# A change to a kernel

A Trainium2 kernel in Tile. Each change is traced through the code before it is run; then its result is given, and at the end why.

## The inputs

From the reference program:

~~~python
D_MODEL = 1024
BATCH = 1
SEQ = 1024
DEPTH = 2
DEC_BATCH = 8
DEC_SEQ = 8
PAST_LEN = 512
PAGE_SIZE = 128
N_META = 16
N_A_LAYERS = DEPTH // 2
N_B_LAYERS = DEPTH - N_A_LAYERS
H_A = 8
DK_A = D_MODEL // (2 * H_A)
DV_A = D_MODEL // H_A
CHUNK_A = 64
GATE_CAP = 15.0
H_B = 16
DH_B = D_MODEL // H_B
Q_BLOCK = 128
D_FF = -(-8 * D_MODEL // (3 * 256)) * 256
EPS = 1e-6
kernel_name = 'fox_mlstm_yoco_step'
_drawn_inputs = setup_inputs
def setup_inputs(seed: int = 0) -> dict:
    key = jax.random.key(seed)
    ks = jax.random.split(key, 32)
    f32 = jnp.float32
    n_pages = PAST_LEN // PAGE_SIZE
    n_phys = (DEC_BATCH * n_pages * 5) // 4
    HK, HV, HD = H_A * DK_A, H_A * DV_A, H_B * DH_B
    def nrm(k, shape, scale=1.0):
        return jax.random.normal(k, shape, f32) * scale
    def gain(k, shape):
        return 1.0 + 0.05 * jax.random.normal(k, shape, f32)
    page_table = jax.random.permutation(ks[8], n_phys)[:DEC_BATCH * n_pages].reshape(DEC_BATCH, n_pages).astype(jnp.int32)
    return {
        'x_prompt': nrm(ks[0], (BATCH, SEQ, D_MODEL)),
        'x_sample': nrm(ks[1], (DEC_BATCH, DEC_SEQ, D_MODEL)),
        'state_C': nrm(ks[2], (N_A_LAYERS, DEC_BATCH, H_A, DK_A, DV_A), 0.5),
        'state_n': nrm(ks[3], (N_A_LAYERS, DEC_BATCH, H_A, DK_A), 0.5),
        'state_m': nrm(ks[4], (N_A_LAYERS, DEC_BATCH, H_A)),
        'cache_k': nrm(ks[5], (n_phys, PAGE_SIZE, H_B, DH_B)),
        'cache_v': nrm(ks[6], (n_phys, PAGE_SIZE, H_B, DH_B)),
        'cache_logf': jax.nn.log_sigmoid(3.0 + nrm(ks[7], (n_phys, PAGE_SIZE, H_B))),
        'page_table': page_table,
        'meta_tokens': nrm(ks[9], (N_META, D_MODEL)),
        'norm_a': gain(ks[10], (N_A_LAYERS, D_MODEL)),
        'w_in_a': nrm(ks[11], (N_A_LAYERS, D_MODEL, 2 * HK + 2 * HV + 2 * H_A), D_MODEL ** -0.5),
        'b_ig_a': nrm(ks[12], (N_A_LAYERS, H_A), 0.5),
        'b_fg_a': 3.0 + nrm(ks[13], (N_A_LAYERS, H_A), 0.5),
        'mh_norm_a': gain(ks[14], (N_A_LAYERS, H_A, DV_A)),
        'w_out_a': nrm(ks[15], (N_A_LAYERS, HV, D_MODEL), HV ** -0.5),
        'norm_kv': gain(ks[16], (D_MODEL,)),
        'w_kvf': nrm(ks[17], (D_MODEL, 2 * HD + H_B), D_MODEL ** -0.5),
        'b_fg_b': 3.0 + nrm(ks[18], (H_B,), 0.5),
        'k_norm_b': gain(ks[19], (DH_B,)),
        'norm_b': gain(ks[20], (N_B_LAYERS, D_MODEL)),
        'w_qo_b': nrm(ks[21], (N_B_LAYERS, D_MODEL, HD + D_MODEL), D_MODEL ** -0.5),
        'q_norm_b': gain(ks[22], (N_B_LAYERS, DH_B)),
        'w_out_b': nrm(ks[23], (N_B_LAYERS, HD, D_MODEL), HD ** -0.5),
        'norm_ffn': gain(ks[24], (DEPTH, D_MODEL)),
        'w_gate_up': nrm(ks[25], (DEPTH, D_MODEL, 2 * D_FF), D_MODEL ** -0.5),
        'w_down': nrm(ks[26], (DEPTH, D_FF, D_MODEL), D_FF ** -0.5),
        'norm_final': gain(ks[27], (D_MODEL,)),
    }
def setup_inputs(seed=0):
    import zlib
    import numpy as np
    out = dict(_drawn_inputs(seed))
    spreads = {}
    factors = {'cache_logf': 2.945, 'norm_b': 8.0, 'q_norm_b': 8.0}
    for name, (base, spread) in spreads.items():
        noise = np.random.default_rng([zlib.crc32(name.encode()), seed]).standard_normal(out[name].shape)
        drawn = base * np.exp(spread * noise) if base else spread * noise
        out[name] = __import__('jax').numpy.asarray(drawn.astype(out[name].dtype))
    for name, factor in factors.items():
        out[name] = (out[name] * factor).astype(out[name].dtype)
    return out
~~~

## The kernel

This version passes the check below. Parts that the changes do not touch are left out, as marked.

~~~python
from contextlib import ExitStack
import concourse.bass as bass
import concourse.tile as tile
from concourse import mybir
from concourse.masks import make_identity
F32 = mybir.dt.float32
F32R = mybir.dt.float32r
I32 = mybir.dt.int32
AF = mybir.ActivationFunctionType
ALU = mybir.AluOpType
AX = mybir.AxisListType
PSUM = bass.MemoryType.PSUM
DRAM = bass.MemoryType.DRAM
P = 128
D = 1024
KT = D // P
NB, NQ = 8, 8
NS = NB * NQ
NM = 16
SEQ = 1024
T0 = NS + NM
T = T0 + SEQ
NP = NM + SEQ
TT = [(0, T0)] + [(T0 + P * i, T0 + P * (i + 1)) for i in range(SEQ // P)]
NT = len(TT)
GRP = [(0, 1, 2), (3, 4, 5), (6, 7, 8)]
TS = [(TT[g[0]][0], TT[g[-1]][1]) for g in GRP]
SL = max(b - a for a, b in TS)
HA, DK, DV = 8, 64, 128
HB, DH = 16, 64
DFF = 2816
NF = DFF // P
PAGE, NPG = 128, 4
# ... lines 34 to 39 left out
LOW = (7, 8, 9, 6)
# ... lines 41 to 47 left out
PURE = (15, 2, 11, 0)
class PairWeights:
# ... lines 50 to 53 left out
    def raw(self, x, f, k, n=1):
# ... lines 55 to 89 left out
    def split(self, x, g):
# ... lines 91 to 97 left out
        for r, n, _ in runs:
            src = self.source(x, r, n)
# ... lines 100 to 102 left out
class Mix:
    def __init__(self, net, H, g, pp):
        self.net, self.nc, self.H, self.g, self.pp = net, net.nc, H, g, pp
# ... lines 106 to 108 left out
    def add(self, o, a, b, pool=False):
# ... lines 110 to 112 left out
    def cast(self, r, src, sign=1.0):
# ... lines 114 to 117 left out
    def rest(self, r, src, sign=1.0):
        hi, lo = self.X[r]
# ... lines 120 to 127 left out
        ps = self.pp.tile([P, 512], F32, name=net.uid("nps"), tag="n")
# ... lines 129 to 142 left out
        self.nc.scalar.activation(y, y, AF.Copy, scale=self.net.gain[:, self.g + m : self.g + m + 1])
# ... lines 144 to 203 left out
class Net:
# ... lines 205 to 207 left out
    def pool(self, name, bufs=1, **kw):
        if kw.get("space") is not DRAM:
            kw.setdefault("reuse_waits", "tile")
        return self.tc.tile_pool(name=name, bufs=bufs, **kw)
    def uid(self, s):
        self.n += 1
        return f"{s}_{self.n}"
    def mm3(self, ps, sh, sl, mh, ml, first, last):
        mm = self.nc.tensor.matmul
        mm(ps, sh, mh, start=first, stop=False)
        mm(ps, sh, ml, start=False, stop=False)
        mm(ps, sl, mh, start=False, stop=last)
    def consts(self):
# ... lines 221 to 224 left out
        self.ident = c.tile([P, P], F32, name="ident")
# ... lines 226 to 247 left out
    def load_w(self, pieces, g=None, nk=KT, keep=None, later=None):
        nc = self.nc
        n = sum(p.shape[1] for p in pieces)
        new = lambda pool, nm, dt, bufs: pool.tile([P, max(nk * n, self.wmin)], dt, name=self.uid(nm), tag=nm, bufs=bufs)[
            :, : nk * n].rearrange("p (k n) -> p k n", k=nk)
        if self.slots:
            x = self.slot
            cut = lambda t: t[:, : nk * n].rearrange("p (k n) -> p k n", k=nk)
            raw = cut(self.slots[x % 2])
            self.slot += 1
        else:
            raw = new(self.wp, "wraw", F32, self.wbufs[0])
        if self.slots and not keep:
            hi, lo = (cut(self.slots[y]) for y in (2 + x % 4, LOW[x % 4]))
        else:
            pool, bufs = (keep, 1) if keep else (self.wp, self.wbufs[1])
            hi, lo = (new(pool, nm, F32R, bufs) for nm in ("whi", "wlo"))
# ... lines 265 to 318 left out
    def tm_proj(self, pieces, g, pp, tag, bufs, evac, then=None, halves=None, only=None):
        n = sum(p.shape[1] for p in pieces)
        halves = halves or [self.tm_half(pieces, g, z) for z in range(2)]
        for i, (t0, t1) in enumerate(TT):
# ... lines 323 to 335 left out
        t0, t1 = TS[t]
# ... lines 337 to 345 left out
    def norm_x(self, H, t, g, sp, pp, inplace=False, psum=False):
        nc = self.nc
        t0, t1 = TS[t]
        n = t1 - t0
        ps = pp.tile([P, 512], F32, name=self.uid("nps"), tag="n")
# ... lines 351 to 410 left out
    def mlp(self, H, w, l, heads=None, cb=None, early=None):
# ... lines 412 to 418 left out
        with self.pool(self.uid("nsp")) as sp, self.pool(self.uid("npp"), bufs=2, space=PSUM) as pn:
# ... lines 420 to 447 left out
            with ExitStack() as c:
# ... lines 449 to 458 left out
                first = ExitStack()
                first.enter_context(self.tc.manual_schedule(engines={E.PE, E.SP, *([E.DVE] if heads else [])}))
                for m in range(len(ws), KT):
                    cut = lambda a: a[:, : KT * P].rearrange("p (k n) -> p k n", k=KT)
                    if cb:
                        raw = cut(slots[m % 3 - 1]) if m % 3 else wp.tile([P, KT, P], F32, name=self.uid("woraw"), tag="raw", bufs=1)
                    else:
                        raw = cut(slots[1 - m % 2])
# ... lines 467 to 575 left out
def load_x(self, sq, split):
    nc, I = self.nc, self.I
    with self.pool("lx", bufs=2) as lp, self.pool("lxp", bufs=2, space=PSUM) as pp:
# ... lines 579 to 609 left out
        for i, (t0, t1) in enumerate(TT):
# ... lines 611 to 619 left out
            hs = lp.tile([P, KT, P], F32, name="hs")
# ... lines 621 to 662 left out
def phase_a(self, vt):
# ... lines 664 to 670 left out
    with ExitStack() as c3:
# ... lines 672 to 683 left out
        st = c3.enter_context(self.pool("stA", bufs=3))
# ... lines 685 to 706 left out
        pp = c3.enter_context(self.pool("ppA", bufs=2, space=PSUM))
# ... lines 708 to 815 left out
        ps = pp.tile([P, 512], F32, name="csps")
        for n in range(NPG):
            nc.tensor.transpose(ps[:, n * P : n * P + P], lp[:, n].rearrange("p b h -> p (b h)"), self.ident)
        nc.scalar.activation(lt, ps, AF.Copy, scale=-1.0)
# ... lines 820 to 825 left out
def rec_prep(self, kp, gates, rp, pp):
    nc, I, O = self.nc, self.I, self.O
    tm, den, ssq = self.fin
    if True:
# ... lines 830 to 871 left out
        if True:
# ... lines 873 to 878 left out
            e, w, li, lf, b, m = (rp.tile([HA, T], F32, name=s) for s in ("eA", "wA", "li", "lf", "bA", "mA"))
            for dst, src in ((li, gates[:, :, :8]), (lf, lf_)):
                yield
                for q in range(3):
                    ps = pp.tile([HA, 512], F32, name=self.uid("rps"), tag="r")
                    i0 = (0, 3, 6)[q]
                    base = TT[i0][0]
# ... lines 886 to 926 left out
            for i0, i1 in ((0, 1), (1, 5), (5, NT)):
                ps = pp.tile([P, 4, 104], F32, name=self.uid("tps"), tag="r")
                L = TT[i0][1] - TT[i0][0]
# ... lines 930 to 1028 left out
def last_state(self, C, nn, rp, pp):
# ... lines 1030 to 1032 left out
    ps = pp.tile([P, P], F32, name="nnp", tag="cps")
    nc.tensor.transpose(ps[:4, :], nn, self.ident)
# ... lines 1035 to 1038 left out
def chunk_load(self, i, rp, pp, kp, C, v, qkD, eD, wD, tm, eb=None):
    nc = self.nc
    t0, t1 = TT[i]
    L = t1 - t0
# ... lines 1043 to 1051 left out
    for o, src in loads if i else loads[1:]:
        q.dma_start(o, src)
# ... lines 1054 to 1057 left out
def first_load(self, R, sp):
# ... lines 1059 to 1064 left out
    n0 = R["n0"] = sp.tile([32, 2, DK], F32, name="n0")
# ... lines 1066 to 1068 left out
    for j in range(4):
        nc.gpsimd.dma_start(n0[j * 8 : j * 8 + 8], I["state_n"][0, 2 * j : 2 * j + 2].rearrange("a h k -> h a k"))
@_add(Net)
def first_sums(self, R, pp):
    nc = self.nc
    ps = pp.tile([P, 512], F32, name="n0p", tag="sps")
    nc.tensor.transpose(ps[:, :32], R["n0"].rearrange("p a k -> p (a k)"), self.ident[:32, :32])
    nc.vector.tensor_copy(R["C0"][:, :, :, DV], ps[:, :32].rearrange("p (j h) -> p j h", h=HA))
@_add(Net)
def chunk_decay(self, i, R, tm, mask):
    nc = self.nc
    L = TT[i][1] - TT[i][0]
# ... lines 1081 to 1086 left out
def chunk_scores(self, i, R, rp, pp, kp, C, v, qkD, eD, wD, tm, f):
    nc = self.nc
    L = TT[i][1] - TT[i][0]
    qk, eb, qw = R["qk"], R["eb"], R["qw"]
    sps = [pp.tile([P, 4, P], F32, name=f"sps{i}{g}", tag="sps") for g in range(2)]
    for j in range(4):
        for g in range(2):
            r = slice(g * 64, g * 64 + 64)
# ... lines 1095 to 1099 left out
    for j in range(4):
        nc.tensor.transpose(kps[:L, j, :], qk[:, 4 + j, :L], self.ident)
# ... lines 1102 to 1117 left out
def chunk_state(self, i, R, pp, kp, C, v, qkD, eD, wD, tm, wcP, f):
    nc = self.nc
    Cn, Cw = C[i % 2], C[2]
    s = slice(NS, T0) if i == 0 else slice(0, P)
    for z in range(2):
        js = slice(2 * z, 2 * z + 2)
        ps = pp.tile([P, 2, DV + 1], F32, name=f"cp{i}{z}", tag="cps")
# ... lines 1125 to 1136 left out
def chunk_out(self, i, R, rp, pp, kp, C, v, qkD, eD, wD, tm, den, ssq, f, sp=None, exp=None):
    nc = self.nc
    L = TT[i][1] - TT[i][0]
# ... lines 1140 to 1143 left out
    def done(ps, g, hs):
        hx = slice(hs[0], hs[0] + 3, 2)
        nc.vector.tensor_copy(den[:L, i, hx], ps[:L, :, DV])
        if i == 0:
            y = R["y"][g]
            nc.scalar.copy(y[:L], ps[:L, :, :DV])
            nps.append((y, hx))
        else:
            nc.scalar.copy(v(i)[:L, hx, :DV], ps[:L, :, :DV])
    new = lambda g: pp.tile([P, 2, DV + 1], F32, name=f"nps{i}{g}", tag="nps")
    if i == 0:
        for g, hs in enumerate(((0, 2), (4, 6), (1, 3), (5, 7))):
            f(4 if g else 8)
            ps = new(g)
            for x, h in enumerate(hs):
# ... lines 1159 to 1161 left out
                for a in range(2):
                    rr = slice(a * 64, a * 64 + 64)
# ... lines 1164 to 1167 left out
                for j in range(4):
                    nc.tensor.matmul(o, qm[:, j * T0 : (j + 1) * T0], R["C0"][:, j, h, :], start=False, stop=(j == 3))
            done(ps, g, hs)
    else:
        for z in range(2):
# ... lines 1173 to 1175 left out
            ps = [new(2 * z + a) for a in range(2)]
# ... lines 1177 to 1180 left out
            for x in range(2):
                for a in range(2):
                    r = slice(a * 64, a * 64 + 64)
# ... lines 1184 to 1195 left out
def squares(self, i, rp, v, ssq, junk=None):
    L = TT[i][1] - TT[i][0]
# ... lines 1198 to 1202 left out
def first_states(self, R, sp, pp, v, wcS, bm, f):
# ... lines 1204 to 1217 left out
    L = T0
# ... lines 1219 to 1228 left out
    ps = pp.tile([P, P], F32, name="nnp", tag="cps")
    nc.tensor.transpose(ps[:32, :], nn, self.ident)
# ... lines 1231 to 1236 left out
def norm_heads(self, t, v, rp):
    nc = self.nc
    tm, den, ssq = self.fin
    g = slice(3 * t, 3 * t + 3)
# ... lines 1241 to 1249 left out
    nc.scalar.activation(f, f, AF.Sqrt, scale=1.0 / DV, bias=self.eps)
# ... lines 1251 to 1253 left out
    def part(x, i):
        L = TT[i][1] - TT[i][0]
# ... lines 1256 to 1258 left out
    parts = [lambda x=x, i=i: part(x, i) for x, i in enumerate(GRP[t])]
    if t == 2:
        self.late = parts
        yield
    for p in parts:
# ... lines 1264 to 1266 left out
def gate_head(self, t, h, v, og, pp, tag):
    nc = self.nc
    yh, yl = self.X[t] if h else self.new_x(t)
    g0, g1 = TS[t]
    n = g1 - g0
    ps = pp.tile([P, 512], F32, name=self.uid("ghps"), tag=tag)
    for i in GRP[t]:
        t0, t1 = TT[i]
        nc.tensor.transpose(ps[:, t0 - g0 : t1 - g0], v(i)[: t1 - t0, h, :DV], self.ident[: t1 - t0, : t1 - t0])
# ... lines 1276 to 1280 left out
def ffn(self, H, flat, l, weights, order, mix, small, each, after, end, early=None):
# ... lines 1282 to 1285 left out
    size = [b - a for a, b in TS]
    hT = [self.dram.tile([P, NF, n], F32, name=f"hT{l}_{t}") for t, n in enumerate(size)]
    with self.pool(f"ffn{l}") as fp, self.pool(f"ffnp{l}", space=PSUM) as pp:
        Tx = {x: tuple(fp.tile([P, 4, SL], F32R, name=f"T{l}_{x}{s}") for s in "hl") for x in (2, 1, 4)}
        cg = ExitStack()
        gp = cg.enter_context(self.pool(f"gu{l}"))
        more = [tuple(gp.tile([P, 2, SL], F32R, name=f"U{l}_{r}{s}") for s in "hl") for r in (9, 6)]
        weights.both.append(tuple(gp.tile([P, 4 * P], F32R, name=f"wl{l}{s}") for s in "hl"))
        fs0 = gp.tile([P, SL], F32, name=f"fs{l}")
        col = lambda h, o: flat[h][:, o : o + SL]
        fs = {"s1": (self.ns[:, 0], col(2, 4 * SL)), "c15": (col(0, 6 * SL), col(2, 5 * SL)),
              "s2": (self.ns[:, 1], col(2, 6 * SL)), "e": (fs0, col(2, 7 * SL)), "t4": (col(1, 6 * SL), self.nr),
              "v2": (col(1, 7 * SL), col(0, 7 * SL))}
        turn = {"s2": "v2", "v2": "e", "e": "t4", "t4": "s2"}
        bank = lambda nm, tag: pp.tile([P, 512], F32, name=self.uid(nm), tag=tag, bufs=2 if tag == "f" else 4)
        tt = nc.vector.tensor_tensor
        add = lambda o, i, j: tt(out=o, in0=i, in1=j, op=ALU.add)
        sub = lambda o, i, j: tt(out=o, in0=i, in1=j, op=ALU.subtract)
        keep = {}
        class Unit:
            def __init__(u, x):
                u.odd, u.f, u.b, u.c = x % 2, x // 2 * 2, {}, {}
                u.at = {}
                for c in fs:
                    o = c
                    for _ in range(0 if u.odd else x // 2 % 4):
# ... lines 1312 to 1325 stand in the diff
                    u.c[c] = u.at[c]
                nc.scalar.copy(u.c[c][:, :n], u.b[b][:, :n])
            def mark(u, c, f, i, j, n=SL):
                g = lambda z: (u.b[z] if isinstance(z, int) else u.c[z])[:, :n]
                if c not in u.c:
                    u.c[c] = u.at[c]
                f(u.c[c][:, :n], g(i), g(j))
            def out(u, c, i, t):
                o, n = u.c[c], size[t]
                if u.odd:
                    tt(out=o[:, :n], in0=o[:, :n], in1=keep[t, i][:, :n], op=ALU.mult)
# ... lines 1337 to 1340 left out
            def steps(u, v):
                z = size[0]
                u.p(17, 0)
                u.copy("s1", 0)
                if v:
                    v.p(19, 0)
                u.p(15, 2)
                u.copy("c15", 2, z)
                u.p(18, 0)
                u.copy("s2", 0)
                if v:
                    v.p(14, 2)
                u.p(10, 2)
                yield
                u.p(8, 0)
                u.copy("e", 0)
                u.mark("e", add, 2, "e")
                if v:
                    v.p(6, 0)
                    v.mark("s2", sub, 0, "s2")
                    v.out("s2", 0, 1)
                    v.p(3, 2)
                    v.mark("e", sub, 2, "e")
                    v.out("e", 0, 2)
                u.p(9, 0)
                u.copy("t4", 0)
                u.p(2, 1)
                u.copy("v2", 1, z)
                u.mark("t4", add, "t4", "v2", z)
                u.p(13, 2)
                yield
                u.p(12, 0)
                u.mark("s1", sub, 0, "s1")
                u.p(5, 1)
                u.p(16, 1)
                u.mark("s1", add, 1, "s1")
                u.out("s1", 1, 1)
                u.p(1, 0)
                u.mark("v2", add, 0, "v2", z)
                u.p(4, 3)
                u.mark("v2", sub, 2, "v2", z)
# ... lines 1382 to 1384 left out
                u.mark("t4", sub, 3, "t4")
                u.p(11, 0)
                u.mark("c15", add, 0, "c15", z)
                u.out("t4", 1, 2)
                u.p(0, 2)
                u.mark("c15", sub, 2, "c15", z)
                u.out("c15", 0, 0)
                yield
            def tail(u):
# ... lines 1394 to 1397 left out
                u.mark("s2", sub, 0, "s2")
                u.out("s2", 0, 1)
                u.p(3, 2)
                u.mark("e", sub, 2, "e")
                u.out("e", 0, 2)
                yield
        cut = lambda ts, n: [tuple(y.rearrange("p k n -> p (k n)")[:, i * 2 * SL : i * 2 * SL + 2 * SL] for y in ts)
# ... lines 1405 to 1408 left out
        hseq = [i for i, (t, z, c) in enumerate(seq) if z == 0 or (t, c) == (2, 0)]
        hraw, hpart, wraw, wpart = {}, {}, {}, {}
        def h_load(j):
            if j < len(hseq):
                t, z, c = seq[hseq[j]]
                n = size[t]
                y, o = ((flat[0], 0), (flat[0], 2 * SL), (flat[2], 0), (flat[2], 2 * SL))[j] if j < 4 else (
# ... lines 1416 to 1418 left out
        def h_split(j):
            if j < len(hseq):
                t, z, c = seq[hseq[j]]
                x0, x1, x2 = (cut(self.X[y], n) for y, n in ((0, 3), (1, 4), (2, 4)))
                a = [y for x in (2, 1, 4) for y in cut(Tx[x], 2)] + x2
                y = a[2] if z else [x0 + x1 + a[:4], a[4:] + x1 + a[:1], a[1:] + a[:1] + a[1:2]][t][c]
                hpart[t, c] = tuple(p[:, : 2 * size[t]].rearrange("p (k n) -> p k n", k=2) for p in y)
# ... lines 1426 to 1443 left out
        def direct(x, t):
            n, ends = size[t], []
            for f in range(2):
# ... lines 1447 to 1452 left out
                def evict(b=b, o=spare[t][f][:, :n], f=f):
                    if x:
                        g = o
                        if t == 2:
                            g = (self.nr, col(0, 7 * SL))[f]
# ... lines 1458 to 1461 left out
                ends.append(evict)
# ... lines 1463 to 1465 left out
        pure = lambda k: y(k, 0)[:, :, : size[0]]
# ... lines 1467 to 1478 left out
        for i, k in enumerate(ks):
# ... lines 1480 to 1537 left out
        weights.sums(3, slice(0, 9))
        u = Unit(2)
        for g, _ in enumerate(u.steps(None)):
            if g == 0:
                weights.split(2, 3)
            if g == 1:
# ... lines 1544 to 1546 left out
                weights.sums(3, slice(9, None))
# ... lines 1548 to 1552 left out
            if g == 3:
                weights.split(3, 2)
                weights.sums(4, slice(0, 9))
        order.close()
        with fixed():
            v = u
            for x in range(3, NF - 1):
                u = Unit(x)
                for g, _ in enumerate(u.steps(v)):
# ... lines 1562 to 1565 left out
                    if g == 1:
                        weights.sums(x + 1, slice(9, None))
                        if x + 2 < NF:
                            weights.load(x + 2)
                    if g == 3 and x + 2 < NF:
                        weights.sums(x + 2, slice(0, 9))
                v = u
        with fixed(E.DVE, E.Activation):
# ... lines 1574 to 1578 left out
            for g, _ in enumerate(u.steps(v)):
# ... lines 1580 to 1587 left out
            for g, _ in enumerate(u.tail()):
# ... lines 1589 to 1605 left out
            for i, (t, z, c) in enumerate(seq):
                n = size[t]
# ... lines 1608 to 1610 left out
                for m in range(4):
# ... lines 1612 to 1614 left out
                    ms = slice(m * P, m * P + P)
                    for k in range(2):
                        self.mm3(o, wh[:, k, ms], wl[:, k, ms], ah[:, k], al[:, k], lead and k == 0, last and k == 1)
                    if last:
                        add(H[t][:, 4 * z + m], H[t][:, 4 * z + m], o)
                        pend.append(lambda t=t, m=4 * z + m: each(t, m))
# ... lines 1621 to 1623 left out
                if last and z and t < 2:
                    pend.append(lambda t=t: ends(t))
# ... lines 1626 to 1633 left out
                if i in (2, 16, 38):
                    y = (2, 16, 38).index(i)
                    nc.gpsimd.dma_start(H[y], self.hD[:, :, TS[y][0] : TS[y][1]])
# ... lines 1637 to 1641 left out
            if after:
                end(fp, pp, after(2))
# ... lines 1644 to 1653 left out
def final(self, H, flat, t, gr, sp, pools):
    nc, O = self.nc, self.O
    pp, pn = pools
    s0 = TS[t][0]
# ... lines 1658 to 1661 left out
    squares = [self.sums[t]] + ([self.nq[:, 1, : TS[t][1] - s0]] if t == 2 else [])
    tiles = [(x, i, TT[i][0], TT[i][1]) for x, i in enumerate(GRP[t])]
# ... lines 1664 to 1666 left out
    for x, i, t0, t1 in tiles:
        L = t1 - t0
        for g in range(2):
            d = t == 2 and x
            ps = pp.tile([P, 512], F32, name=self.uid("fin"), tag="d" if d else "f", bufs=4 if d else 2)
            for k in range(4):
                nc.tensor.transpose(ps[:L, k * P : k * P + P], H[t][:, 4 * g + k, t0 - s0 : t1 - s0], self.ident)
            turned.append(ps)
            if (x, g) == (0, 1):
                for y, _, a, b in tiles:
                    for z, sq in enumerate(squares):
                        nc.tensor.matmul(ss[: b - a, y : y + 1], sq[:, a - s0 : b - s0], self.ones[:, 0:1],
                                         start=z == 0, stop=z == len(squares) - 1)
                for L, y, yy in ((T0, 0, 1), (P, 1, 3)) if t == 0 else ((P, 0, 3),):
                    nc.scalar.activation(r[:L, y:yy], ss[:L, y:yy], AF.Sqrt, scale=1.0 / D, bias=self.eps[:L])
# ... lines 1682 to 1684 left out
            for xx, gg in (((0, 0), (0, 1)) if x == 0 else ((x, g),)):
                _, ii, a, b = tiles[xx]
                L = b - a
                gs = slice(gg * 512, gg * 512 + 512)
# ... lines 1689 to 1697 left out
def first_values(self, fp, pp, norm):
# ... lines 1699 to 1701 left out
    for t in range(3):
        vs = self.ny(f"vf{t}").rearrange("p k t -> p (k t)").rearrange("p (i d) -> p i d", i=3)
        for x, i in enumerate(GRP[t]):
            m = TT[i][1] - TT[i][0]
# ... lines 1706 to 1713 left out
        self.value_rows(vs, 3 * t, slice(0, 256))
@_add(Net)
def first_weights(self, z):
    if z == 0:
        self.vhalves = []
    self.vhalves.append(self.load_w([self.I["w_kvf"][z * 512 : (z + 1) * 512, D : D + 256]], G_KV + 4 * z, nk=4))
# ... lines 1720 to 1725 left out
def value_rows(self, t, i0, cs):
# ... lines 1727 to 1729 left out
    for po, so in ((flat(O["p_v"][0]), flat(O["s_v"].rearrange("b t h d -> (b t) h d"))), (self.vD, self.vsD)):
        if i0 == 0:
            self.nc.gpsimd.dma_start(so[:, cs], t[:NS, 0, :])
            self.nc.gpsimd.dma_start(po[:NM, cs], t[NS:T0, 0, :])
        a = max(i0, 1)
        self.nc.gpsimd.dma_start(po[NM + (a - 1) * P : NM + (i0 + n - 1) * P, cs].rearrange("(i p) d -> p i d", p=P),
                                 t[:, a - i0 :, :])
@_add(Net)
def phase_b(self, ys, w7, cb):
# ... lines 1739 to 1742 left out
    self.kS = scr("kS", [8, P, T0])
    self.og2D = scr("og2D", [8, P, T])
    self.cD = scr("cD", [HB, NP])
    self.lfD = scr("lfD", [NS, HB])
    ck = ExitStack()
    sk = ck.enter_context(self.pool("spk"))
    with self.pool("fb", bufs=2) as fp, self.pool("fbp", bufs=2, space=PSUM) as pp:
        gn = fp.tile([P, DH], F32, name="gk", bufs=1)
        nc.scalar.dma_start(gn, I["k_norm_b"].partition_broadcast(P))
        gc = fp.tile([P, 2], F32, name="gqk", bufs=1)
# ... lines 1753 to 1756 left out
        lf = fp.tile([P, NT, HB], F32, name="lfB", bufs=1)
        nc.gpsimd.memset(lf, 0.0)
        def out_rows(t, po, so, cs):
            nc.gpsimd.dma_start(so[:, cs], t[:NS, 0, :])
            nc.gpsimd.dma_start(po[:NM, cs], t[NS:T0, 0, :])
            nc.gpsimd.dma_start(po[NM:, cs].rearrange("(i p) d -> p i d", p=P), t[:, 1:, :])
        flat = lambda a: a.rearrange("t h d -> t (h d)")
        for c in (3, 1, 2):
            vs = fp.tile([P, NT, 256], F32, name=f"vst{c}", tag="vst")
            def evac(i, m, ps):
                nc.scalar.copy(vs[:m, i, :], ps[:m, :256])
                if c == 3:
                    nc.scalar.copy(lf[:m, i, :], ps[:m, 256:272])
            self.tm_proj([wkv[:, D + 256 * c : D + 256 * c + (272 if c == 3 else 256)]], G_KV, pp, "b", 4, evac)
# ... lines 1771 to 1777 stand in the diff
                masks = self.sample_masks(sk)
                self.page = {}
                self.load_page(sk, 0)
        behind = []
        for w, g, gi, dst in ((wkv, G_KV, 0, self.kD), (wqo, G_B, 1, self.qD)):
            gcol = gc[:, gi : gi + 1]
            for c in range(4):
                raw = fp.tile([P, NT, 256], F32, name=self.uid("raw"), tag="raw")
                nc.gpsimd.memset(raw[NS:, 0, :], 0.0)
                ss = fp.tile([P, NT, 4], F32, name=self.uid("ss"), tag="ss")
                nc.gpsimd.memset(ss, 1.0)
                def evac(i, m, ps):
                    nc.scalar.copy(raw[:m, i, :], ps[:m, :256])
                    sq = fp.tile([P, 256], F32, name=self.uid("sqb"), tag="sqb")
                    nc.scalar.activation(sq[:m], ps[:m, :256], AF.Square)
# ... lines 1793 to 1818 stand in the diff
                        nc.gpsimd.tensor_tensor(out=v4, in0=v4, in1=gn.unsqueeze(1).broadcast_to([P, 12, DH]),
                                                op=ALU.mult)
                    if gi == 0 and q == 2:
                        out_rows(raw, flat(O["p_k"][0]), flat(O["s_k"].rearrange("b t h d -> (b t) h d")),
                                 slice(256 * c, 256 * c + 256))
                def then(q, raw=raw, ss=ss, turn=turn):
                    qs = slice(3 * q, 3 * q + 3)
                    nc.scalar.activation(ss[:, qs], ss[:, qs], AF.Sqrt, scale=1.0 / DH, bias=self.eps)
                    nc.vector.reciprocal(ss[:, qs], ss[:, qs])
                    v4 = raw[:, qs, :].rearrange("p i (h d) -> p (i h) d", d=DH)
                    nc.vector.tensor_tensor(out=v4, in0=v4, in1=ss[:, qs, :].rearrange(
                        "p i h -> p (i h)").unsqueeze(2).broadcast_to([P, 12, DH]), op=ALU.mult)
                    if behind:
                        behind.pop()()
                    behind.append(lambda: turn(q, v4))
# ... lines 1834 to 1836 left out
        n = TS[0][1]
        ps = pp.tile([P, 512], F32, name="og0ps", tag="b", bufs=4)
        self.fm_cols(ps[:, :n], *w0, 0)
        behind.pop()()
        for x in range(2):
            s = fp.tile([P, NT, 256], F32, name=f"og0s{x}", tag="vst").rearrange("p i d -> p (i d)")[:, 1900 : 1900 + n]
# ... lines 1843 to 1846 left out
    with self.pool("spp") as sp, self.pool("sp2", bufs=2) as s2, self.pool("gb", bufs=3) as fp, \
            self.pool("spps", bufs=2, space=PSUM) as pp:
        def gates():
            for m in range(7):
# ... lines 1851 to 1853 left out
                for t, (t0, t1) in enumerate(TS):
# ... lines 1855 to 1859 left out
                    for k in range(KT):
                        self.mm3(ps[:, :n], wh[:, k, :], wl[:, k, :], xh[:, k, :], xl[:, k, :], k == 0, k == KT - 1)
                        if k == KT - 1:
                            s = fp.tile([P, SL], F32, name=self.uid("ogb"), tag="ogb")
                            nc.scalar.activation(s[:, :n], ps[:, :n], AF.Sigmoid)
                            nc.gpsimd.dma_start(self.og2D[m, :, t0:t1], s[:, :n])
                        yield
        with self.tc.manual_schedule(engines={mybir.EngineType.PE}):
            self.attend_sample(sk, sp, s2, pp, cq, ncn, masks, ys, gates())
    ck.close()
    cb.close()
# ... lines 1871 to 1879 stand in the diff
        self.log_sigmoid(fp, lf, [P, NT, HB], "B")
        nc.gpsimd.dma_start(O["s_logf"].rearrange("b t h -> (b t) h"), lf[:NS, 0, :])
        nc.gpsimd.dma_start(self.lfD, lf[:NS, 0, :])
        nc.gpsimd.dma_start(O["p_logf"][0, :NM], lf[NS:T0, 0, :])
        nc.gpsimd.dma_start(O["p_logf"][0, NM:].rearrange("(i p) h -> p i h", p=P), lf[:, 1:, :])
# ... lines 1885 to 1891 stand in the diff
                nc.tensor.transpose(ps[:, t0 - g0 : t1 - g0], lf[: t1 - t0, i, :], self.ident[: t1 - t0, : t1 - t0])
            nc.scalar.activation(lt[:, g0:g1], ps[:, : g1 - g0], AF.Copy, scale=-1.0)
        on = fp.tile([HB, NP], F32, name="onB")
        nc.gpsimd.memset(on, 1.0)
        cn = fp.tile([HB, NP], F32, name="cnB")
# ... lines 1897 to 1903 stand in the diff
    yield
@_add(Net)
def softmax_rows(self, pool, s, n, mx, cq, tag, bufs=3, divide=True):
    nc = self.nc
    L = s.shape[0]
    nb = pool.tile([P, 3], F32, name=self.uid("nb"), tag=f"nb{tag}", bufs=bufs)[:L]
    nc.vector.scalar_tensor_tensor(out=nb[:, 0:1], in0=mx, scalar=cq, in1=cq, op0=ALU.subtract, op1=ALU.subtract,
                                   reverse0=True)
    nc.scalar.activation(s[:, :n], s[:, :n], AF.Exp, bias=nb[:, 0:1], accum_out=nb[:, 1:2])
    nc.vector.reciprocal(nb[:, 2:3], nb[:, 1:2])
    if not divide:
        return nb[:, 2:3]
    nc.gpsimd.tensor_tensor(out=s[:, :n], in0=s[:, :n], in1=nb[:, 2:3].broadcast_to([L, n]), op=ALU.mult)
@_add(Net)
def sample_prep(self, sp):
    nc, I, O = self.nc, self.I, self.O
    ln = sp.tile([P, NQ], F32, name="csn")
    for b in range(NB):
        nc.gpsimd.dma_start(ln[b * HB : (b + 1) * HB, :], self.lfD[b * NQ : (b + 1) * NQ, :].rearrange("t h -> h t"))
# ... lines 1923 to 1939 left out
    qi = sp.tile([P, HB, NQ], F32, name="qi", tag="rm")
# ... lines 1941 to 1945 left out
def row_mask(self, tmp, out, n):
    nc = self.nc
    for h in range(P // n):
        x = tmp[:, h, :]
        nc.gpsimd.memset(x, 0.0)
        nc.gpsimd.affine_select(out=x, in_=x, compare_op=ALU.is_ge, fill=NEG, base=-n * h, pattern=[[-1, n]],
                                channel_multiplier=1)
        nc.gpsimd.affine_select(out=x, in_=x, compare_op=ALU.is_ge, fill=NEG, base=n * h + n - 1, pattern=[[0, n]],
# ... lines 1954 to 1956 left out
def sample_masks(self, sp):
# ... lines 1958 to 1960 left out
    for c in range(4):
        x = dm[32 * c : 32 * c + 32]
        nc.gpsimd.affine_select(out=x, in_=x, compare_op=ALU.is_ge, fill=0.0, base=0, pattern=[[-8, 4], [0, DH]],
                                channel_multiplier=1)
        nc.gpsimd.affine_select(out=x, in_=x, compare_op=ALU.is_ge, fill=0.0, base=7, pattern=[[8, 4], [0, DH]],
                                channel_multiplier=-1)
    m16 = sp.tile([P, NM], F32, name="m16")
    mi = sp.tile([P, P // NM, NM], F32, name="mi", tag="rm")
    self.row_mask(mi, m16, NM)
    qb = []
    for z in range(2):
        q = sp.tile([P, 8, 32], F32, name=f"qb{z}")
        nc.gpsimd.memset(q, 0.0)
        qb.append(q)
    return dm, m16, qb
@_add(Net)
def load_page(self, sk, b, part=range(NPG)):
    if part[0] == 0:
        self.page[b] = []
    for n in part:
# ... lines 1981 to 1983 left out
        self.page[b].append(p)
@_add(Net)
def attend_sample(self, sk, sp, s2, pp, cq, ncn, masks, Y, fill):
# ... lines 1987 to 1990 left out
    kt = sp.tile([P, 8, T0], F32, name="ktS")
# ... lines 1992 to 1998 left out
    def load_v(b, n, vp):
# ... lines 2000 to 2002 left out
        vp.append(p)
# ... lines 2004 to 2006 left out
    def load(b):
# ... lines 2008 to 2015 left out
        for z in range(2):
            r = slice(z * 64, z * 64 + 64)
# ... lines 2018 to 2021 left out
    def turn(b, n):
        R = rows[b]
        kT = R["kT", n] = early.pop(0) if early else s2.tile([P, 8, PAGE], F32, name=f"kT{b}{n}", tag="kT")
        for g in range(2):
            pk = pp.tile([P, 4, P], F32, name=f"ktp{b}{n}{g}", tag="kt")
            for j in range(4):
                nc.tensor.transpose(pk[:, j, :], R["kp"][n][:, (4 * g + j) * P : (4 * g + j + 1) * P], self.ident)
# ... lines 2029 to 2032 left out
            R["ps"] = pp.tile([P, PAST], F32, name=f"sps{b}", tag="s", bufs=1)
        for u in range(2):
            for c in range(4):
                nc.tensor.matmul(R["ps"][32 * c : 32 * c + 32, n * PAGE : (n + 1) * PAGE], R["Q"][:, 2 * c + u, :],
                                 R["kT", n][:, 2 * c + u, :], start=(u == 0), stop=(u == 1))
    def new_keys(b):
# ... lines 2039 to 2046 left out
        nc.vector.tensor_tensor_reduce(out=s[:, :PAST], in0=R["ps"], in1=R["nck"], scale=1.0, scalar=NEG, op0=ALU.add,
                                       op1=ALU.max, accum_out=mx[:, 0:1])
        nc.vector.tensor_tensor_reduce(out=s[:, PAST:], in0=pn[:, :NS], in1=ncn[:, b, :], scale=1.0,
                                       scalar=mx[:, 0:1], op0=ALU.add, op1=ALU.max, accum_out=mx[:, 1:2])
        R["r"] = self.softmax_rows(s2, s, NK, mx[:, 1:2], cq[:, b : b + 1], "S", 2, divide=False)
    def turn_p(b):
# ... lines 2053 to 2055 left out
        ps = pp.tile([P, 4, P], F32, name=f"ptp{b}", tag="kt")
        for n in range(NPG):
            nc.tensor.transpose(ps[:, n, :], s[:, n * P : n * P + P], self.ident)
        nc.scalar.copy(pt[:, :4, :], ps)
        nc.tensor.transpose(pn[:NS, 64 : 64 + P], s[:, PAST:], self.ident)
        nc.vector.tensor_copy(pt[:NS, 4, :], pn[:NS, 64 : 64 + P])
    def product(b):
# ... lines 2063 to 2065 left out
        for n in range(NPG + 1):
            for c in range(4):
                src, m = (R["vp"][n], P) if n < NPG else (vn, NS)
                nc.tensor.matmul(po[32 * c : 32 * c + 32, :256], pt[:m, n, 32 * c : 32 * c + 32],
                                 src[:, 256 * c : 256 * c + 256], start=(n == 0), stop=(n == NPG))
# ... lines 2071 to 2075 left out
    def out(b):
        po = rows[b]["po"]
        bs = slice(b * NQ, (b + 1) * NQ)
        nc.tensor.transpose(po[:DH, 256 : 256 + P], rows[b]["o1"], self.ident)
# ... lines 2080 to 2127 left out
    vm = sp.tile([NM, D], F32, name="vmS", tag="vnS")
    nc.sync.dma_start(vm, self.vD[:NM])
    for g in range(2):
        nm = sp.tile([P, NM], F32, name=f"nm{g}")
        cm = sp.tile([P, 1], F32, name=f"cm{g}")
        for h in range(8):
            hh = 8 * g + h
            nc.sync.dma_start(nm[h * NM : (h + 1) * NM], self.cD[hh, :NM].partition_broadcast(NM))
            nc.sync.dma_start(cm[h * NM : (h + 1) * NM], self.cD[hh, :NM].unsqueeze(1))
# ... lines 2137 to 2139 left out
        for j in range(4):
            for z in range(2):
                r = slice(z * 64, z * 64 + 64)
                nc.vector.tensor_copy(Q[r, j, (2 * j + z) * NM : (2 * j + z + 1) * NM], qt[r, 4 * g + j, NS:])
        pn = pp.tile([P, 512], F32, name=f"mps{g}", tag="sn", bufs=1)
        for j in range(4):
            nc.tensor.matmul(pn[:, :NM], Q[:, j, :], kt[:, 4 * g + j, NS:], start=(j == 0), stop=(j == 3))
        s = s2.tile([P, NM], F32, name=f"sM{g}", tag="sM")
        mx = s2.tile([P, 2], F32, name=f"mxM{g}", tag="mx")
        nc.vector.tensor_tensor_reduce(out=s, in0=pn[:, :NM], in1=nm, scale=1.0, scalar=NEG, op0=ALU.add,
                                       op1=ALU.max, accum_out=mx[:, 0:1])
        f(6)
        self.softmax_rows(s2, s, NM, mx[:, 0:1], cm, "S", 2)
        nc.tensor.transpose(pn[:NM, 64 : 64 + P], s, self.ident)
        pt = s2.tile([NM, P], F32, name=f"ptM{g}", tag="ptM")
        nc.vector.tensor_copy(pt, pn[:NM, 64 : 64 + P])
# ... lines 2156 to 2160 left out
        for z in range(2):
            r = slice(z * 64, z * 64 + 64)
            nc.vector.tensor_copy(Y[r, 4 * g : 4 * g + 4, NS:T0], po[r, :, z * NM : z * NM + NM])
# ... lines 2164 to 2170 left out
def attend_prompt(self, ys, slots, both, w):
    nc, tc = self.nc, self.tc
    with self.pool("ap", bufs=1) as sp, self.pool("ap2", bufs=2) as s2, self.pool("app", bufs=2, space=PSUM) as pp:
        mask = sp.tile([P, P], F32, name="mneg")
        nc.gpsimd.memset(mask, 0.0)
        nc.gpsimd.affine_select(out=mask, in_=mask, compare_op=ALU.is_ge, fill=NEG, base=0, pattern=[[-1, P]],
# ... lines 2177 to 2181 left out
        def last_gate():
            for t, (t0, t1) in enumerate(TS):
# ... lines 2184 to 2193 left out
        def first_tile():
            og0 = w7f[1][:, : KT * T0].rearrange("p (k n) -> p k n", k=KT)
            nc.sync.dma_start(og0, self.og2D[:, :, :T0].rearrange("m p t -> p m t"))
            yield
            nc.vector.tensor_tensor(out=ys, in0=ys, in1=og0, op=ALU.mult)
            self.split(ys, self.X[0][0][:, :, :T0], self.X[0][1][:, :, :T0])
# ... lines 2200 to 2207 left out
        def load_k(hp, e):
            kq = first.pop(hp, None) or place_k(hp)
            ncb = firstc.pop(hp) if hp in firstc else place_c(hp)
            for x, (t, d) in enumerate(zip(kq, (self.qD[0], self.kD[0], self.kD[1], self.qD[1]))):
# ... lines 2212 to 2215 left out
        def load_v(hp, e):
            cs = slice(hp * P, hp * P + P)
# ... lines 2218 to 2220 left out
            e.dma_start(vr[:NM, 8, :], self.vD[8 * P :, cs])
            og = {}
            for g in QG:
                og[g] = firsto.pop() if firsto else s2.tile([P, 256], F32, name=f"og{hp}_{g}", tag="ogP", bufs=8)
                e.dma_start(og[g], self.og2D[hp, :, T0 + 256 * g : T0 + 256 * g + 256])
# ... lines 2226 to 2228 left out
        row = lambda hp, qb, z: s2.tile([P, NM + P * qb + more.get(qb, 0)], F32, name=f"s{hp}_{qb}_{z}",
                                        tag=f"s{qb}")[:, : NM + P * qb]
        first, firstc, firsts = {}, {}, {}
# ... lines 2232 to 2234 left out
        first[1], firstc[1] = place_k(1), place_c(1)
# ... lines 2236 to 2239 left out
        smalls = {"sm": [P, 2, 2], "mx": [P, 2, 4], "nb": [P, 2], "r": [P, 2, 2]}
# ... lines 2241 to 2245 left out
        cut = lambda a: a[:, : KT * P].rearrange("p (k n) -> p k n", k=KT)
# ... lines 2247 to 2262 left out
        def scores(hp, g):
# ... lines 2264 to 2269 left out
            for u in range(2):
# ... lines 2271 to 2281 left out
                for n in KSPLIT[qb]:
# ... lines 2283 to 2287 left out
                    parts = [(0, n)] if at + n < nk else [(0, n - P), (n - P, n)]
                    spread, scale = between.pop() if between else (None, None)
# ... lines 2290 to 2302 left out
                    if at == nk:
                        nb = firstm.pop("nb", None)
                        if nb is None:
                            nb = s2.tile([P, 2], F32, name=f"nb{hp}_{qb}", tag="nb", bufs=4)
# ... lines 2307 to 2311 left out
        def exps(n):
            for _ in range(n):
                _, _, ss, u, nb, sm = todo_exp.pop(0)
# ... lines 2315 to 2317 left out
        def units(hp, g):
# ... lines 2319 to 2324 left out
            for j0 in range(0, nf, 2):
# ... lines 2326 to 2362 left out
                def scale(hold=hold):
# ... lines 2364 to 2499 left out
~~~

## The check

Each version is built for the chip and then run in the instruction-level simulator with its race detector on. The run must end, and the outputs must be finite and agree with the reference within bounds. A version can fail by a data race, a semaphore race, a deadlock, NaN or inf, wrong values, a read of memory that it has not written, or a refusal by the build. The simulator fills memory that was never written with NaN and refuses most reads of bytes that still belong to an earlier tile. Tile gives a tile its slot at its first write; tiles of one tag take their slots in the order in which the code first writes them, while other ready work may be reordered; a deadlock over slots is found when the kernel is built. The race detector takes semaphore waits and drains, with what follows from them, as order. Queue order serves between TensorE's matmuls and transposes, except in the row-tile case below; on another engine it does not order a compute instruction's write after an earlier compute instruction's read, whatever the distance. It also counts as data races, when nothing orders them, two engines on one PSUM bank and 32-partition quadrant, reads included; two matmuls from different row tiles of one tiling mode into one bank and quadrant; and two Pool instructions in which different Q7 cores both read or both write the same 16 partitions, the cores being counted from each operand's start partition. A wait on an engine's compute instruction covers its earlier compute instructions. Most reads of SBUF or PSUM bytes last written under another tensor's name are refused, padding included.

## Change 1, to the kernel above

~~~diff
--- before.py
+++ after.py
@@ -1312,14 +1312,14 @@
                         o = turn.get(o, o)
                     u.at[c] = fs[o][x % 2]
             def p(u, r, b):
-                n = size[0] if r in PURE else SL
+                n = size[0] if r in PURE or r == 10 else SL
                 new = b not in u.b
                 if new:
                     u.b[b] = bank(f"m{b}", "f" if b in (1, 3) else "d")
                 w, x = weights.part(r), mix.X[r]
                 for k in range(2):
                     for i, (p, q) in enumerate(((0, 0), (0, 1), (1, 0))):
-                        nc.tensor.matmul(u.b[b][:, :n], w[p][:, k], x[q][:, k], start=new and k == i == 0,
+                        nc.tensor.matmul(u.b[b][:, :n], w[p][:, k], x[q][:, k, :n], start=new and k == i == 0,
                                          stop=k == 1 and i == 2, skip_group_check=True)
             def copy(u, c, b, n=SL):
                 if c not in u.c:
@@ -1771,7 +1771,7 @@
             cs = slice(256 * c, 256 * c + 256)
             self.value_rows(vs, 0, cs)
             if c == 3:
-                forget = self.forget(lf)
+                forget = self.forget(lf, pp)
             next(forget, None)
             if c == 3:
                 cq, ncn = self.sample_prep(sk)
@@ -1793,26 +1793,47 @@
                     nc.vector.tensor_reduce(out=ss[:m, i, :], in_=sq[:m].rearrange("p (h d) -> p h d", d=DH),
                                             op=ALU.add, axis=AX.X)
                 def turn(q, v4, c=c, raw=raw, gi=gi, gcol=gcol, dst=dst):
+                    g0, g1 = TS[q]
+                    ps = pp.tile([P, 4, 512], F32, name=self.uid("btp"), tag="bt", bufs=1)
+                    flat4 = ps.rearrange("p b n -> p (b n)")
+                    whole = [i for i in GRP[q] if TT[i][1] - TT[i][0] == P]
+                    nb = len(whole)
+                    step, base = (256, 0) if nb == 2 else (168, 24)
+                    wide = flat4[:, base : base + 4 * nb * step].rearrange("p (m c) -> p m c", c=step)
+                    for hp in range(2):
+                        hs = slice(hp * P, hp * P + P)
+                        if q == 0:
+                            nc.tensor.transpose(ps[:, hp, P : P + T0], raw[:T0, 0, hs], self.ident[:T0, :T0])
+                        for x in range(nb):
+                            for b in range(4):
+                                y = (x + b // 2) % 2 if nb == 2 else x
+                                m = b * nb + y
+                                z = m % 4
+                                r = slice(32 * z, 32 * z + 32)
+                                o = base + m * step + hp * 32
+                                nc.tensor.transpose(flat4[:, o : o + 32], raw[r, whole[m // 4], hs], self.ident[r, r])
                     for hp in range(2):
                         f = 2 * c + hp
-                        ps = pp.tile([P, 512], F32, name=self.uid("btp"), tag="bt")
-                        g0, g1 = TS[q]
-                        n = g1 - g0
-                        for i in GRP[q]:
-                            t0, t1 = TT[i]
-                            nc.tensor.transpose(ps[:, t0 - g0 : t1 - g0], raw[: t1 - t0, i, hp * P : hp * P + P],
-                                                self.ident[: t1 - t0, : t1 - t0])
+                        first = ps[:, hp, P : P + T0]
+                        n0 = NM if q == 0 else 0
+                        n = n0 + nb * P
+                        cut = lambda a: a[:, n0:n].rearrange("p (m c) -> p m c", c=32)
+                        src = wide[:, :, hp * 32 : hp * 32 + 32]
                         hi = fp.tile([P, SL], F32R, name=self.uid("bhi"), tag="bhi")
                         lo = fp.tile([P, SL], F32R, name=self.uid("blo"), tag="blo")
-                        nc.scalar.activation(hi[:, :n], ps[:, :n], AF.Copy, scale=gcol)
-                        nc.vector.scalar_tensor_tensor(out=lo[:, :n], in0=ps[:, :n], scalar=gcol,
-                                                       in1=hi[:, :n].bitcast(F32), op0=ALU.mult, op1=ALU.subtract)
-                        o = max(NS - g0, 0)
+                        parts = [(src, cut(hi), cut(lo))]
+                        if q == 0:
+                            parts.append((first[:, NS:], hi[:, :NM], lo[:, :NM]))
+                        for x, h, l in parts:
+                            nc.scalar.activation(h, x, AF.Copy, scale=gcol)
+                            nc.vector.scalar_tensor_tensor(out=l, in0=x, scalar=gcol, in1=h.bitcast(F32),
+                                                           op0=ALU.mult, op1=ALU.subtract)
+                        o = max(g0 - NS, 0)
                         for z, x in enumerate((hi, lo)):
-                            nc.gpsimd.dma_start(dst[z][f, :, g0 + o - NS : g1 - NS], x[:, o:n].bitcast(F32))
+                            nc.gpsimd.dma_start(dst[z][f, :, o : g1 - NS], x[:, :n].bitcast(F32))
                         if q == 0:
                             st = ys[:, f] if gi else fp.tile([P, T0], F32, name=self.uid("bst"), tag="bst")
-                            nc.vector.tensor_scalar(out=st, in0=ps[:, :T0], scalar1=gcol, scalar2=None, op0=ALU.mult)
+                            nc.vector.tensor_scalar(out=st, in0=first, scalar1=gcol, scalar2=None, op0=ALU.mult)
                             if gi == 0:
                                 nc.gpsimd.dma_start(self.kS[f], st)
                     if gi == 0:
@@ -1871,9 +1892,9 @@
     self.wmin = 0
     self.slots = None
 @_add(Net)
-def forget(self, lf):
+def forget(self, lf, pp):
     nc, I, O = self.nc, self.I, self.O
-    with self.pool("fg") as fp, self.pool("fgp", bufs=1, space=PSUM) as pp:
+    with self.pool("fg") as fp:
         bf = fp.tile([P, HB], F32, name="bf")
         nc.scalar.dma_start(bf, I["b_fg_b"].partition_broadcast(P))
         nc.vector.tensor_tensor(out=lf, in0=lf, in1=bf.unsqueeze(1).broadcast_to([P, NT, HB]), op=ALU.add)
@@ -1885,7 +1906,7 @@
         yield
         lt = fp.tile([HB, T], F32, name="ltB")
         for q in range(3):
-            ps = pp.tile([HB, 512], F32, name=f"fgps{q}", tag="fg")
+            ps = pp.tile([P, 512], F32, name=f"fgps{q}", tag="b", bufs=4)[:HB]
             g0, g1 = TS[q]
             for i in GRP[q]:
                 t0, t1 = TT[i]
@@ -1897,7 +1918,7 @@
         nc.vector.tensor_tensor_scan(cn, on, lt[:, NS:], 0.0, ALU.mult, ALU.add)
         nc.gpsimd.dma_start(self.cD, cn)
         yield
-        ps = pp.tile([P, 8, HB], F32, name="fgcq", tag="fg")
+        ps = pp.tile([P, 512], F32, name="fgcq", tag="b", bufs=4)[:, : 8 * HB].rearrange("p (i h) -> p i h", h=HB)
         for i in range(8):
             nc.tensor.transpose(ps[:, i, :], cn[:, NM + i * P : NM + (i + 1) * P], self.ident[:HB, :HB])
         nc.vector.tensor_copy(self.cqP, ps)
~~~

### Trace

1. The hunks, in order.
- `Unit.p`: the width `n` becomes `size[0]` for r == 10 as well as for `PURE`. The moving operand becomes `x[q][:, k, :n]`. It touches the FFN banks with tags "f" and "d".
- `forget(lf, pp)`: called with the "fbp" PSUM pool.
- `turn`: one [P, 4, 512] PSUM tile, tag "bt", bufs 1, replaces two one-bank tiles. Full 128-row transposes become 32-row ones. `hi` and `lo` now start at token NS.
- `forget` signature: its own PSUM pool "fgp" is removed.
- `fgps{q}` and `fgcq`: moved to tag "b", 4 buffers.

2. Sizes. T0 = 64 + 16 = 80. TS = (0, 336), (336, 720), (720, 1104), so size = 336, 384, 384 and SL = 384. For r in (15, 2, 11, 0) and now r = 10, `n` is 336; for every other r it is 384.

3. Operand shapes in `p`. In the passing code r = 10 had an output of 384 columns with moving operand `x[q][:, k]`, so X[10] is 384 wide. The new cut `[:, k, :n]` takes 336 of it, and input and output agree. For `PURE` entries the cut keeps widths equal too. A matmul of at most 384 fp32 columns stays inside a bank, so the instruction is legal.

4. Who supplies columns 336:384 of a bank that r = 10 feeds? Run `u.steps(None)` for x = 2, which is the first use of `steps` in the printed lines.
- `u.p(17, 0)` fills bank 0 to 384; `u.copy("s1", 0)` reads it.
- `u.p(15, 2)`: bank 2 is new, so `u.b[2] = bank("m2", "d")`; n = 336, start on the first matmul. `u.copy("c15", 2, z)` has z = 336 and reads only written columns.
- `u.p(18, 0)`, copy to "s2"; v is None, so no r = 14 matmul.
- `u.p(10, 2)`: new is False, n is now 336. Before the change this wrote 0:384, overwriting 336:384 where the bits were clear and adding below.
- After the yield: `u.p(8, 0)`, `u.copy("e", 0)`, then `u.mark("e", add, 2, "e")`.

5. The width of that `mark`. Its signature is `mark(u, c, f, i, j, n=SL)` and the call passes no z, so `g(2)` is `u.b[2][:, :384]`. VectorE therefore reads columns 336:384 of the tile "m2". Its writers so far are r = 15 and r = 10, both 0:336. The next 384-wide writer of bank 2, `u.p(13, 2)`, stands after the read. Nothing printed writes the 48 remaining columns.

6. Could another write fill them? For a middle trip, x = 5, v is unit 4: `v.p(14, 2)` goes through `v.b[2]`, a different tile, because each Unit starts with `u.b = {}`. `start=` clears bits and not data; the Trainium skill's PSUM page says that bytes which the matmul does not write keep their old data. Even if X[10] were zero there, the old matmul had to write that zero; now stale bytes remain. These 192 bytes per partition belong to an earlier tile of that bank, or were never written. The suspicion holds: the read is out of what was written, on every schedule.

7. Does the value matter? "e" is later used by `v.out("e", 0, 2)` with size[2] = 384, so the tail is live output for token group 2. The read is refused before that matters.

8. The "bt" layout. With nb = 2, step = 256: m = 0..7, bank m // 2 = b, columns 0:64 and 256:320 of each bank; `first` is at 128:208 in banks 0 and 1, with no overlap. With nb = 3: o = 24 + 168m; m = 2 ends at 424, m = 3 starts at 528 in bank 1, m = 11 ends at 1936, and `wide` stops at 2040. Every m is written once per hp, and both hp loops finish before any evacuation. Token order: `whole[m // 4]` with z = m % 4 places 32-token blocks in order, so `cut` matches `src`.

9. The stores. For q = 0, o = 0, n = 16 + 256 = 272 and the destination is 0:272. For q = 1, o = 272, end 656, n = 384. q = 2 gives 656:1040. The columns 0:16 of `hi` come from `first[:, 64:80]`. All bytes read were written.

10. PSUM space: "b" 4 banks and "bt" 4 banks make 8, with the old "fgp" pool gone. `forget`'s two shapes fit a 2 KiB bank, and both consumers read only transposed regions: 0:g1-g0 and all of 8 × 16 columns. Further users of `pp` in left-out lines are not visible.

11. Row tiles in "bt". `raw[r, ...]` with r = 32z has K = 32, so each z is another row tile. For nb = 2 the order of (bank, z) is (0,0), (1,2), (2,1), (3,3), (0,1), (1,3), (2,0), (3,2). Bank 0 thus gets z = 0 and then z = 1 on all 128 output partitions, four instructions apart. Is that ordered? The skill's PSUM page says that different row tiles may not access one bank at the same time and that software must synchronise them. The printed code puts no wait between these two, and queue order does not serve across row tiles. Matmuls are described as completing in program order, which may make it harmless on the array, but for the detector this is a second fault candidate, a data race.

12. Ranking. The FFN read is certain by the printed lines and appears in the first unit that runs `steps`. FFN of layer 0 feeds the hidden state from which phase B computes keys and queries, so it comes before `turn` (the caller is left out, so this order rests on DEPTH = 2 and the layer split). The first failure expected is a VectorE read of columns 336:384 of "m2" that this tile never received; the row-tile race in "bt" comes later.

Verdict before the run: it reads memory that it has not written, or goes out of bounds (chance of passing: 4 in 100).

### Result

The version read memory that it had not written, or went out of bounds.

~~~text
RuntimeError: Attempt to read data for psum tensor m2_430_6306 (id: 304) accessed memory that's potentially conflicting with
  - mp_426_6180 (line 1300, 
~~~

## Trying a fix

Steps 4 to 6 found it. `u.mark("e", add, 2, "e")` reads 384 columns of `m2_430_6306`, but r = 15 and the narrowed r = 10 write 336. Columns 336:384 still belong to `mp_426_6180`, allocated by `bank` at line 1300. Only r = 10's width must return.

~~~diff
--- before.py
+++ after.py
@@ -1313,5 +1313,5 @@
                     u.at[c] = fs[o][x % 2]
             def p(u, r, b):
-                n = size[0] if r in PURE or r == 10 else SL
+                n = size[0] if r in PURE else SL
                 new = b not in u.b
                 if new:
~~~

`u.p(10, 2)` again covers 0:384 before `mark` reads it, writing fresh values where r = 15 left the bits clear. The harmless `:n` cut stays, as does the whole phase B change, with 4 + 4 PSUM banks. The main risk is the fault of step 11: "bt" puts different 32-row tiles into one bank with only queue order between them, which the detector may well report as a data race. Chance of passing: 42 in 100.

The patched version failed with a data race.

~~~text
PsumBankConflict: PSUM bank conflict (core 0): PE WRITE(btp_618_13713) and the earlier PE WRITE(btp_618_13713) both use PSUM bank 4, partitions 0-31, and nothing orders them: the earlier instruction is PE instruction #8473 and engine PE is only synchronized with PE instructions through #8399. PSUM collision: two Tensor Engine matmuls from different row tiles (stationary operands at SBUF partitions 0 and 32, tiling mode 32x128) write the same PSUM bank quadrant (partitions 0-127 and 0-127) without ordering. The PE array runs different row tiles of one tiling mode concurrently; on trn2 this is NRT error 1004 (PSUM_COLLISION) at 4 or more fp32 columns per matmul and silently wrong sums at 1-2 columns. Order the two with a semaphore wait, or put them on different banks. (neuron-cc's scheduler fences such pairs, in a pass concourse does not run; Tile serializes the accesses to each PSUM bank.)
[cut]
~~~

### A second try, on top of the first

The first fault is gone: the "m2" read no longer appears, and the race foreseen in step 11 now shows. Both writes in the message belong to `btp_618_13713`, in PSUM bank 4, with stationary operands at partitions 0 and 32. In `turn`, bank `m // nb` holds successive values of m, while the row tile is `z = m % 4`. With nb = 2 the tile's first bank gets m = 0 from z = 0, then m = 1 from z = 1. With nb = 3 each bank gets three row tiles. The rotation through `y` does not order them, and PE is synchronized with PE only through #8399, short of the earlier write, PE #8473. A repair must give each row tile its own bank. Bank z can hold both halves of every whole tile, and each evacuation can gather one tile's 32-column blocks across the four banks.

~~~diff
--- before.py
+++ after.py
@@ -1796,9 +1796,6 @@
                     g0, g1 = TS[q]
                     ps = pp.tile([P, 4, 512], F32, name=self.uid("btp"), tag="bt", bufs=1)
-                    flat4 = ps.rearrange("p b n -> p (b n)")
                     whole = [i for i in GRP[q] if TT[i][1] - TT[i][0] == P]
                     nb = len(whole)
-                    step, base = (256, 0) if nb == 2 else (168, 24)
-                    wide = flat4[:, base : base + 4 * nb * step].rearrange("p (m c) -> p m c", c=step)
                     for hp in range(2):
                         hs = slice(hp * P, hp * P + P)
@@ -1806,11 +1803,8 @@
                             nc.tensor.transpose(ps[:, hp, P : P + T0], raw[:T0, 0, hs], self.ident[:T0, :T0])
                         for x in range(nb):
-                            for b in range(4):
-                                y = (x + b // 2) % 2 if nb == 2 else x
-                                m = b * nb + y
-                                z = m % 4
+                            for z in range(4):
                                 r = slice(32 * z, 32 * z + 32)
-                                o = base + m * step + hp * 32
-                                nc.tensor.transpose(flat4[:, o : o + 32], raw[r, whole[m // 4], hs], self.ident[r, r])
+                                o = x * 64 + hp * 32
+                                nc.tensor.transpose(ps[:, z, o : o + 32], raw[r, whole[x], hs], self.ident[r, r])
                     for hp in range(2):
                         f = 2 * c + hp
@@ -1818,9 +1812,9 @@
                         n0 = NM if q == 0 else 0
                         n = n0 + nb * P
-                        cut = lambda a: a[:, n0:n].rearrange("p (m c) -> p m c", c=32)
-                        src = wide[:, :, hp * 32 : hp * 32 + 32]
+                        cut = lambda a, x: a[:, n0 + x * P : n0 + x * P + P].rearrange("p (z c) -> p z c", c=32)
                         hi = fp.tile([P, SL], F32R, name=self.uid("bhi"), tag="bhi")
                         lo = fp.tile([P, SL], F32R, name=self.uid("blo"), tag="blo")
-                        parts = [(src, cut(hi), cut(lo))]
+                        parts = [(ps[:, :, x * 64 + hp * 32 : x * 64 + hp * 32 + 32], cut(hi, x), cut(lo, x))
+                                 for x in range(nb)]
                         if q == 0:
                             parts.append((first[:, NS:], hi[:, :NM], lo[:, :NM]))
~~~

Bank z now receives 32-row transposes only from row tile z, so no such pair shares a bank. Blocks fill columns 0:128 for q = 0, clear of `first` at 128:208, and 0:192 otherwise. Each `cut` restores token order x, z, c. The tile still takes four banks. The evacuations rise to two or three per half, with operands of the same rank as before. The remaining risk is a fault in later code that this message hid. Chance of passing: 82 in 100.

The patched version passed the check.

The runs confirm both faults; the patch cures them, though not run on a chip. It gives up the 336-column r = 10 and the single wide evacuation. "Only r = 10's width must return" is too strong: passing `z` to that `mark` also ends the read; its values rest on left-out lines. "A repair must give each row tile its own bank": the message also allows a wait. "Two or three per half": `parts` holds three for every q.

## Why change 1 failed

Two rules decide the case. The check refuses most reads of bytes that still belong to an earlier tile, this VectorE read among them; before the change the 384-wide r = 10 matmul wrote them. It also counts as a race, when nothing orders them, two matmuls from different row tiles of one tiling mode in one bank and quadrant; before the change the tall transposes used no 32-row tiles.

A chip would be harmed by either. The Trainium skill's PSUM page says that unwritten bytes keep old data, which would enter "e", and that such matmuls collide.

The trace in hindsight. Steps 4, 5 and 11 decided it, and all three hold. The first result settles the doubt in step 6: the bytes belonged to an earlier tile. The order in step 12, FFN before `turn`, rested on a left-out caller; the runs agree with it.

The race of step 11 was hidden until the first fault was gone, and the next run reported it. That answers the step's question: program-order completion did not count as order across row tiles. The step's remark that it may make the pair harmless on the array is wrong: the message gives error 1004 from 4 fp32 columns per matmul, and these transposes write 32.

To carry over. When a change narrows a matmul that shares a PSUM bank with others, list the widths of all writes through the same tile up to each read, and check that together they wrote every column that each read takes, a default width included. When it splits transposes over row tiles, list which row tiles of one tiling mode write each bank and quadrant; two different ones need a wait or an explicit drain between them, or separate banks or quadrants.
